# A change to a kernel

A Trainium2 kernel in raw Bass. Each change is traced through the code before it is run; then its result is given, and at the end why.

## The inputs

From the reference program:

~~~python
D_MODEL = 1024
BATCH = 1
SEQ = 256
DEPTH = 2
DEC_BATCH = 8
DEC_SEQ = 4
PAST_LEN = 1024
PAGE_SIZE = 128
N_AB = (DEPTH + 1) // 2
N_C = DEPTH // 2
MLA_HEADS = 8
Q_LORA = 384
KV_LORA = 256
NOPE_DIM = 64
ROPE_DIM = 32
QK_DIM = NOPE_DIM + ROPE_DIM
V_DIM = 64
ROPE_THETA = 10000.0
Q_BLOCK = 128
GLA_HEADS = 4
GLA_DK = 128
GLA_DV = 128
GLA_GATE_RANK = 16
GLA_TAU = 16.0
GLA_CHUNK = 64
S5_GROUP = 16
S5_GROUPS = D_MODEL // S5_GROUP
S5_STATE = 64
DT_MIN = 0.001
DT_MAX = 0.1
D_FF = 4 * D_MODEL
PLE_DIM = 256
EPS = 1e-6
IN_SPLITS = (Q_LORA, KV_LORA, ROPE_DIM, GLA_HEADS * GLA_DK, GLA_HEADS * GLA_DK,
             GLA_HEADS * GLA_DV, GLA_GATE_RANK, GLA_HEADS * GLA_DV)
IN_AB = sum(IN_SPLITS)
MIX_AB = MLA_HEADS * V_DIM + GLA_HEADS * GLA_DV
kernel_name = 'mla_gla_s5_hybrid_step'
~~~

The reference program's inputs, by name, type and shape:

~~~text
x_prompt: float32 [1, 256, 1024]
x_sample: float32 [8, 4, 1024]
cache_ckv: float32 [1, 80, 128, 256]
cache_kpe: float32 [1, 80, 128, 32]
state_gla: float32 [1, 8, 4, 128, 128]
state_s5_re: float32 [1, 8, 64, 64]
state_s5_im: float32 [1, 8, 64, 64]
page_table: int32 [8, 8]
p_prompt: float32 [2, 1, 256, 256]
p_sample: float32 [2, 8, 4, 256]
g_norm_ab: float32 [1, 1024]
w_in_ab: float32 [1, 1024, 2736]
g_qlat: float32 [1, 384]
w_uq: float32 [1, 384, 768]
g_kvlat: float32 [1, 256]
w_ukv: float32 [1, 256, 1024]
g_qh: float32 [1, 96]
g_kh: float32 [1, 96]
w_gla_a2: float32 [1, 16, 512]
b_gla_a: float32 [1, 512]
g_gla_o: float32 [1, 128]
w_out_ab: float32 [1, 1024, 1024]
g_norm_c: float32 [1, 1024]
s5_a_re: float32 [1, 64, 64]
s5_a_im: float32 [1, 64, 64]
s5_log_dt: float32 [1, 64]
s5_b_re: float32 [1, 64, 64, 16]
s5_b_im: float32 [1, 64, 64, 16]
s5_c_re: float32 [1, 64, 16, 64]
s5_c_im: float32 [1, 64, 16, 64]
s5_d: float32 [1, 1024]
w_glu: float32 [1, 1024, 2048]
g_norm_mlp: float32 [2, 1024]
w_up: float32 [2, 1024, 4096]
w_down: float32 [2, 4096, 1024]
g_norm_ple: float32 [2, 1024]
w_ple_gate: float32 [2, 1024, 1024]
w_ple_proj: float32 [2, 256, 1024]
~~~

## The kernel

This version passes the check below. Parts that the changes do not touch are left out, as marked.

~~~python
from contextlib import ExitStack
import numpy as np
import concourse.bass as bass
from concourse import mybir
F32 = mybir.dt.float32
I32 = mybir.dt.int32
ALU = mybir.AluOpType
ACT = mybir.ActivationFunctionType
AX = mybir.AxisListType
P = 128
D, DB = 1024, 8
TP, NS, TS = 256, 8, 4
# ... lines 13 to 16 left out
QB, KB = 3, 2
# ... lines 18 to 24 left out
SB = 32
J = TP // TS + NS
JP = TP // TS
# ... lines 28 to 32 left out
UNITS = (["cq01", "cq2kv0", "kv1x"] + ["gq0", "gq1", "gk0", "gk1", "gv0", "gv1", "gr0", "gr1"]
# ... lines 34 to 37 left out
U = {n: i for i, n in enumerate(UNITS)}
def lay(sizes):
    at, out = 0, {}
# ... lines 41 to 44 left out
CONST, NCONST = lay([("ident", 128), ("tri", 128), ("tri4", 32), ("causal", 384), ("newmask", 32),
                     ("perm", 128), ("cosN", T), ("sinN", T), ("cosC", 256), ("sinC", 256), ("page4", 4),
                     ("seqmask", 8)])
PARAM, NPARAM = lay([("g_ab", 8), ("g_mlp0", 8), ("g_ple0", 8), ("g_c", 8), ("g_mlp1", 8), ("g_ple1", 8),
# ... lines 49 to 57 left out
class Groups:
    def __init__(self):
        self.of = {}
        self.order = {"main": 0, "side": 0}
        self.freed = [0] * 8
    def add(self, name, kind, readers=1):
        n = self.order[kind]
        bank = n % 4 + (4 if kind == "side" else 0)
        self.of[name] = (kind, bank, n + 1, self.freed[bank], readers)
        self.order[kind] += 1
        self.freed[bank] += readers
def plan():
    g = Groups()
    side = lambda name, r=1: g.add(name, "side", r)
    main = lambda name, r=1: g.add(name, "main", r)
# ... lines 73 to 85 left out
        for tt in range(3):
# ... lines 87 to 102 left out
    for tt in range(2):
# ... lines 104 to 121 left out
    for tt in range(3):
# ... lines 123 to 146 left out
    main("ol0", 2)
    pairs(26, NP)
    side("mT1")
    side("mB1", 2)
    side("l1")
    main("ol1", 2)
    side("oa")
    for i in range(8):
        main(("out", i))
# ... lines 156 to 165 stand in the diff
        side(("ss", 1 + 3 * L))
        for i in range(FB):
            main(("up", L, i), 2)
        if L == 0:
            for i in range(8):
                side(("G", i), 4)
            for i in range(16):
                side(("BT", i))
        for i in range(8):
            main(("down", L, i))
        side(("ss", 2 + 3 * L))
        for i in range(8):
            main(("proj", L, i))
            main(("gate", L, i), 1)
    return g
def program(nc, ins, outs):
    g = plan()
    ctx = ExitStack()
    with ctx:
        sb = lambda name, n, dt=F32: ctx.enter_context(nc.sbuf_tensor(name, [P, n], dt))
# ... lines 186 to 188 left out
        nT = sb("nT", DB * T)
        sq = sb("sq", 4 * T)
        rs = sb("rs", T)
# ... lines 192 to 194 left out
        pT = sb("pT", 2 * T)
# ... lines 196 to 198 left out
        arena = sb("arena", NARENA)
        tmp = sb("tmp", 600)
        PS = [ctx.enter_context(nc.psum_tensor(f"ps{i}", [P, 512], F32)) for i in range(8)]
        def view(buf, offset, size, **shape):
            v = buf[:, offset:offset + size]
            if shape:
                keys = list(shape)
                v = v.rearrange("p (" + " ".join(keys) + ") -> p " + " ".join(keys), **{k: shape[k] for k in keys})
            return v
        ab = lambda name, **s: view(arena, *AB[name], **s)
        s5 = lambda name, **s: view(arena, *S5A[name], **s)
        cst = lambda name, **s: view(const, *CONST[name], **s)
        prm = lambda name, **s: view(par, *PARAM[name], **s)
        bc = lambda ap, shape: ap.broadcast_to(shape)
        h3 = view(hT, 0, DB * T, b=DB, t=T)
        n3 = view(nT, 0, DB * T, b=DB, t=T)
# ... lines 215 to 230 left out
        S = ab("S", k=NPG, b=NS, c=32)
# ... lines 232 to 253 left out
        at = kto
# ... lines 255 to 283 left out
        mix = n3
        Bre, Bim = s5("Bre", s=SB, i=4, c=32), s5("Bim", s=SB, i=4, c=32)
        Cre, Cim = s5("Cre", s=SB, i=5, c=32), s5("Cim", s=SB, i=5, c=32)
        toep = s5("toep", s=SB, i=4, c=32)
        a2 = s5("a2", f=FB, t=T)
        to0, a20, b0 = S5A["toep"][0], S5A["a2"][0], S5A["Bre"][0]
        braw = [view(arena, to0 + 512 * i, 512, s=SB, c=16) for i in range(2)]
# ... lines 291 to 308 stand in the diff
         unstack_in, out_done) = sems("const_in params_in x_in w_in lin_in p_in0 p_in1 kpe_in table_in wukT_in s5raw_in x0_in "
                                      "stack_in unstack_in out_done")
        main_ready, side_ready, sumsq_step, atto_half, cpage_used = sems("main_ready side_ready sumsq_step atto_half cpage_used")
        dve_step, act_step = sems("dve_step act_step")
        (ones_set, ga_one, qbd_zero, s5_zero, toep_zero, sq_ready, n_ready, cqn_ready, ckvn_ready, kpeg_ready, kpe_squared, kper_ready, qh_ready, kh_ready,
# ... lines 314 to 325 stand in the diff
        page_in = [sem(f"page_in{i}") for i in range(4)]
        table2_in = sem("table2_in")
        cpage_in = [sem(f"cpage_in{i}") for i in range(SLOTS)]
        evacuated = [sem(f"evacuated{i}") for i in range(8)]
        block = ctx.enter_context(nc.Block())
        def result(eng, name):
            kind, bank, n = g.of[name][:3]
            eng.wait_ge(main_ready if kind == "main" else side_ready, n)
            return PS[bank]
        def bank_of(name):
            return evacuated[g.of[name][1]]
        def copied(eng, name, n=None):
            _, bank, _, before, readers = g.of[name]
            eng.wait_ge(evacuated[bank], before + (readers if n is None else n))
        def unit_done(u):
            n = UNITS[u]
            last = {"cq01": "cq1", "cq2kv0": "ckv0", "kv1x": "ga"}.get(n)
            if last is None:
# ... lines 344 to 350 left out
                    last = ("up", int(n[2]), 2 * int(n[4:]) + 1)
                elif n[:4] == "down":
                    last = ("down", int(n[4]), int(n[6:]) // 2)
                elif n[:4] == "proj":
                    last = ("proj", int(n[4]), 7)
                elif n[:4] == "gate":
                    last = ("gate", int(n[4]), 2 * int(n[6:]) + 1)
# ... lines 358 to 363 stand in the diff
            sp.dma_start(par[:, :], ins["param"]).then_inc(params_in, 16)
            sp.dma_start(hT[:, :], ins["x"]).then_inc(x_in, 16)
            sp.dma_start(table2[0:1, :], ins["table"]).then_inc(table2_in, 16)
            def weights(lo, hi):
                for u in range(lo, hi):
                    if u >= RING:
                        sp.wait_ge(main_ready, unit_done(u - RING))
                    sp.dma_start(ring[u % RING][:, :], ins["stream"][u]).then_inc(unit_in[u % RING], 16)
            def page(n):
                return sp.value_load(table2[0:1, n:n + 1], min_val=0, max_val=POOL - 1)
            def page_pairs(lo, hi):
                for p in range(lo, hi):
                    if p >= 4:
                        sp.wait_ge(side_ready, g.of[("sc", p - 4)][2])
                    for j in range(2):
                        sp.dma_start(pages[:, p % 4, j].rearrange("p k n -> p (k n)"),
                                     ins["ckvT"][bass.ds(page(2 * p + j), 1)].rearrange("o p n -> (o p) n")).then_inc(page_in[p % 4], 16)
            def value_pages(lo, hi):
                for n in range(lo, hi):
                    m = n - SLOTS
                    if m >= 0:
                        sp.wait_ge(cpage_used, m + 1 if m < 31 else m)
                    if m >= 31:
                        sp.wait_ge(main_ready, g.of["ol0"][2])
                    sp.dma_start(cpages[:, n % SLOTS], ins["ckv"][bass.ds(page(n), 1)].rearrange("o p n -> (o p) n")).then_inc(cpage_in[n % SLOTS], 16)
            first = U["up0_0"] + 1
            weights(0, first)
            sp.wait_ge(table2_in, 16)
            sp.wait_ge(main_ready, g.of["kpss"][2])
            page_pairs(0, 22)
            sp.wait_ge(gmix_ready, GH)
            copied(sp, ("su", GH - 1, 1))
            value_pages(0, SLOTS)
            page_pairs(22, 30)
# ... lines 398 to 404 stand in the diff
                pool.memset(ones[:, i * P:(i + 1) * P], v).then_inc(ones_set, 1)
            pool.memset(eps[:, :], EPS).then_inc(ones_set, 1)
            pool.memset(ga[0:32, :], 1.0).then_inc(ga_one, 1)
            pool.memset(ab("qbd"), 0.0).then_inc(qbd_zero, 1)
            pool.memset(ab("qpe"), 0.0).then_inc(qbd_zero, 1)
            pool.dma_start(table[0:1, :], ins["table"]).then_inc(table_in, 16)
            pool.wait_ge(table_in, 16)
            def page(b, k):
                return pool.value_load(table[0:1, b * NPG + k:b * NPG + k + 1], min_val=0, max_val=POOL - 1)
            for i in range(NG):
                for j in range(4):
                    pg = page(i // 2, 4 * (i % 2) + j)
                    pool.dma_start(kpe[32 * j:32 * j + 32, i, :], ins["kpeT"][bass.ds(pg, 1)].rearrange("o p k -> (o p) k")).then_inc(kpe_in, 16)
            pool.dma_start(arena[:, 0:AB["cqn"][0]], ins["wu"]).then_inc(w_in, 16)
            pool.dma_start(arena[:, So + 1024:So + 2048], ins["wukT"]).then_inc(wukT_in, 16)
            pool.dma_start(lin[0:17, :], ins["lin"]).then_inc(lin_in, 16)
            pool.dma_start(pT[:, :], ins["p"][0]).then_inc(p_in0, 16)
            pool.wait_ge(ckvn_ready, 1)
            pool.dma_start(outs["ckv"], ab("ckvn")).then_inc(out_done, 16)
            copied(pool, "kpe")
            pool.dma_start(outs["kpe"], kpen[64:96, :]).then_inc(out_done, 16)
            pool.wait_ge(main_ready, g.of[("att", H - 1)][2])
            for h in range(GH + 1):
                if h >= 2:
                    copied(pool, ("su", h - 2, 0))
                    copied(pool, ("su", h - 2, 1))
                    pool.dma_start(outs["gla_s"][h - 2], s0[h % 2].rearrange("p b v -> p (b v)")).then_inc(s0_out[h % 2], 16)
                if h < GH:
                    if h >= 2:
                        pool.wait_ge(s0_out[h % 2], 16 * (h // 2))
                    pool.dma_start(s0[h % 2].rearrange("p b v -> p (b v)"), ins["s0"][h]).then_inc(s0_in[h % 2], 16)
            for h in range(GH):
                copied(pool, ("gs", h, 1))
            for h in range(GH):
                pool.dma_start(outs["gla_p"][h], st[:, h, 3]).then_inc(out_done, 16)
            copied(pool, ("su", GH - 1, 0))
            copied(pool, ("su", GH - 1, 1))
            pool.dma_start(outs["gla_s"][GH - 1], s0[(GH - 1) % 2].rearrange("p b v -> p (b v)")).then_inc(s0_out[(GH - 1) % 2], 16)
            copied(pool, "oa")
            pool.wait_ge(out_done, 16 * (2 + GH))
            for i in range(2):
                pool.wait_ge(s0_out[i], 16 * GH // 2)
            for i, n in enumerate(("b_re", "b_im")):
                pool.dma_start(arena[:, to0 + 512 * i:to0 + 512 * i + 512], ins[n]).then_inc(s5raw_in, 16)
            for i, n in enumerate(("c_re", "c_im")):
                pool.dma_start(arena[:, to0 + 1024 + 512 * i:to0 + 1536 + 512 * i], ins[n]).then_inc(s5raw_in, 16)
# ... lines 451 to 474 stand in the diff
        @block.tensor
        def _(pe):
            def bank(name):
                _, b, _, before, _ = g.of[name]
                if before:
                    pe.wait_ge(evacuated[b], before)
                return PS[b]
            def ready(ins, name):
                ins.then_inc(main_ready if g.of[name][0] == "main" else side_ready, 1)
            def unit(name):
                u = U[name]
                pe.wait_ge(unit_in[u % RING], 16 * (u // RING + 1))
                return ring[u % RING]
            def sumsq(k):
                ps = bank(("ss", k))
                for b in range(DB):
                    pe.wait_ge(sq_ready, 8 * k + b + 1)
# ... lines 492 to 496 left out
            def project(name, w, col, m, width, rhs, wait=None, base=0, off=0, blocks=DB, last=True, first=True):
# ... lines 498 to 506 left out
            def norm_wait(k):
                return lambda b: pe.wait_ge(n_ready, 8 * k + b + 1)
# ... lines 509 to 586 left out
            ident = cst("ident")
# ... lines 588 to 594 left out
            for h in range(H):
                mm = pe.matmul(ps[0:TN, h * TN:h * TN + TN], kh[0:QK, h, TP:T], qh[0:QK, h, TP:T], start=h == 0, stop=h == H - 1,
                               skip_group_check=True)
# ... lines 598 to 625 left out
            for q in range(4):
                for k in range(KB):
                    at = (q * KB + k) * 64
# ... lines 629 to 696 left out
            for h in range(GH):
# ... lines 698 to 709 left out
                for c in range(1, NCH):
                    mm = pe.matmul(ps[:, GC * c:GC * c + GC], st[:, h, c - 1], qb[:, h, GC * c:GC * c + GC], start=False, stop=c == NCH - 1,
                                   skip_group_check=True)
# ... lines 713 to 731 left out
            def weighted_values(c):
# ... lines 733 to 741 left out
                for n in range(32 * c, 32 * c + 32):
                    pe.wait_ge(cpage_in[n % SLOTS], 16 * (n // SLOTS + 1))
                    b, kk = n // NPG, n % NPG
                    for k in range(KB):
                        at = P * k + 32 * (b - 4 * c)
# ... lines 747 to 793 left out
            def s5_matrices():
                pe.wait_ge(b_copied, 16)
                pe.wait_ge(c_copied, 20)
                for i in range(8):
                    ps = bank(("G", i))
                    for s in range(4):
                        for n, (bm, cm) in enumerate(((Bre, Cre), (Bim, Cim))):
                            blk = 4 * i + s
# ... lines 802 to 804 left out
                for i in range(16):
                    ps = bank(("BT", i))
                    bm = (Bre, Bim)[i % 2]
                    for s in range(4):
                        mm = pe.transpose(ps[:, P * s:P * s + P], bm[:, 4 * (i // 2) + s].rearrange("p i c -> p (i c)"), ident)
                    ready(mm, ("BT", i))
            def ple(L):
# ... lines 812 to 814 left out
                for i in range(8):
                    project(("proj", L, i), wp, P * i, P, D, lambda k: p3[:, k], blocks=2)
                    if i % 2 == 0:
                        w = unit(f"gate{L}_{i // 2}")
                    project(("gate", L, i), w, P * (i % 2), P, 256, nk, norm_wait(2 + 3 * L) if i == 0 else None)
            mlp(0)
            ple(0)
            sumsq(3)
# ... lines 823 to 829 stand in the diff
                        blk = 2 * i + s
# ... lines 831 to 849 stand in the diff
                project(("glu_a", i), w, 0, P, 256, nk)
                project(("glu_g", i), w, P, P, 256, nk)
            mlp(1)
            ple(1)
        @block.scalar
        def _(act):
            step = [0]
            def link(ins):
                step[0] += 1
                ins.then_inc(act_step, 1)
                act.wait_ge(act_step, step[0])
            def squares(k):
                for b in range(DB):
# ... lines 863 to 870 left out
                    act.activation(sq3[:, b % 4], h3[:, b], ACT.Square).then_inc(sq_ready, 1)
# ... lines 872 to 885 left out
            act.activation(kpen[64:96, :], ps[64:96, 0:T], ACT.Copy).then_inc(bank_of("kpe"), 1)
            ps = result(act, "ga")
            act.wait_ge(ga_one, 1)
            act.activation(ga[0:16, :], ps[0:16, 0:T], ACT.Copy).then_inc(bank_of("ga"), 1)
            copied(act, "kpe")
            act.activation(sq96k[64:96], bc(kpen[64:96, :].unsqueeze(1), [32, H, T]), ACT.Square).then_inc(kpe_squared, 1)
            rsqrt(tA, "cqss", scale=1.0 / (QB * P))
            rsqrt(tB, "ckvss", scale=1.0 / (KB * P))
            for i in range(GH):
                ps = result(act, ("gq", i))
                act.activation(gq[:, i], ps[:, 0:T], ACT.Copy, scale=float(GD) ** -0.5).then_inc(bank_of(("gq", i)), 1)
# ... lines 897 to 912 left out
            for tt in range(2):
                ps = result(act, ("v", tt))
                act.activation(vtok[:, tt], ps[:, :], ACT.Copy).then_inc(bank_of(("v", tt)), 1)
            ps = result(act, "ctok")
            act.activation(ab("ctok")[0:TN, :], ps[0:TN, 0:256], ACT.Copy).then_inc(bank_of("ctok"), 1)
# ... lines 918 to 928 left out
            for h in range(H):
# ... lines 930 to 936 left out
                if h >= 2:
                    if h % 2 == 0:
                        act.wait_ge(atto_half, h // 2)
                    else:
                        act.wait_ge(main_ready, g.of[("atto", (h - 2) // 2)][2])
                act.activation(pTt[:, h % 2], ps[:, 0:384], ACT.Copy).then_inc(bank_of(("attT", h)), 1)
# ... lines 943 to 959 left out
            for h in range(GH):
                ps = result(act, ("ktok", h))
                act.activation(ktok[:, h, 0:TP], ps[:, 0:TP], ACT.Copy).then_inc(bank_of(("ktok", h)), 1)
                act.activation(ktok[0:TN, h, TP:384], ps[0:TN, TP:384], ACT.Copy).then_inc(bank_of(("ktok", h)), 1)
# ... lines 964 to 977 left out
            def weights(c):
                copied(act, f"mB{c}")
                act.activation(S[:, :, 4 * c:4 * c + 4], S[:, :, 4 * c:4 * c + 4], ACT.Exp, scale=SCALE).then_inc(p_all, 1)
                new = ab("snew")[0:TN, P * c:P * c + P]
                act.activation(new, new, ACT.Exp, scale=SCALE).then_inc(p_all, 1)
# ... lines 983 to 1003 left out
            act.wait_ge(out_done, 16 * (2 + GH))
            act.activation(cf(0), prm("log_dt"), ACT.Exp).then_inc(s5_exp, 1)
# ... lines 1006 to 1008 left out
            act.activation(cf(4), cf(1), ACT.Exp).then_inc(s5_sin, 1)
            act.activation(cf(5), cf(2), ACT.Sin).then_inc(s5_sin, 1)
            act.activation(cf(6), cf(2), ACT.Sin, scale=0.5).then_inc(s5_sin, 1)
            table_with_exp_and_ln()
            act.wait_ge(s5_zero, 1)
            for e in range(4):
# ... lines 1015 to 1018 left out
                for r, dst in enumerate((Bre, Bim)):
                    for half in range(2):
                        lo = 64 * half
                        act.activation(dst[lo:lo + 64, :, 3 - e, 16 * half:16 * half + 16], src[r][lo:lo + 64], ACT.Copy).then_inc(b_copied, 1)
            for e in range(5):
# ... lines 1024 to 1027 left out
                for r, dst in enumerate((Cre, Cim)):
                    for half in range(2):
                        lo = 64 * half
                        act.activation(dst[lo:lo + 64, :, e, 16 * half:16 * half + 16], src[r][lo:lo + 64], ACT.Copy,
# ... lines 1032 to 1035 left out
            for i in range(8):
                ps = result(act, ("G", i))
                copied(act, ("G", i), 2)
                for k in (2, 3):
                    act.activation(toep[32 * k:32 * k + 32, 4 * i:4 * i + 4, k:4], ps[0:32, :].rearrange("p (s i c) -> p s i c", s=4, i=4)[:, :, 0:4 - k],
                                   ACT.Copy).then_inc(bank_of(("G", i)), 1)
            for i in range(0, 16, 2):
                ps = result(act, ("BT", i))
                act.activation(Bre[:, 2 * i:2 * i + 4].rearrange("p s i c -> p (s i c)"), ps[:, :], ACT.Copy).then_inc(bank_of(("BT", i)), 1)
            squares(2)
            rsqrt(rs[:, :], ("ss", 2))
# ... lines 1047 to 1060 stand in the diff
            rsqrt(rs[:, :], ("ss", 4))
            for i in range(FB):
                relu(1, i)
            squares(5)
            rsqrt(rs[:, :], ("ss", 5))
            gates(16, [("gate", 1, i) for i in range(8)])
        @block.vector
        def _(dve):
            step = [0]
            V = nc.vector
            def link(ins):
                step[0] += 1
                ins.then_inc(dve_step, 1)
                dve.wait_ge(dve_step, step[0])
            def norm(k, gain):
                copied(dve, ("ss", k))
                for b in range(DB):
# ... lines 1078 to 1081 left out
                    V.scalar_tensor_tensor(o, x, gain[:, b:b + 1], r, ALU.mult, ALU.mult).then_inc(n_ready, 1)
# ... lines 1083 to 1085 left out
            for i in range(3):
                ps = result(dve, f"cq{i}")
                copied(dve, f"cq{i}", 1)
                V.tensor_scalar(cqn[:, i], ps[:, 0:T], prm("g_qlat")[:, i:i + 1], None, ALU.mult).then_inc(bank_of(f"cq{i}"), 1)
            for i in range(2):
                ps = result(dve, f"ckv{i}")
                copied(dve, f"ckv{i}", 1)
                V.tensor_scalar(ckvn[:, i], ps[:, 0:T], prm("g_kvlat")[:, i:i + 1], None, ALU.mult).then_inc(bank_of(f"ckv{i}"), 1)
            for name, n, x, done in (("cqss", QB, cqn, cqn_ready), ("ckvss", KB, ckvn, ckvn_ready)):
                copied(dve, name)
                V.tensor_tensor(x, x, bc((tA if n == QB else tB).unsqueeze(1), [P, n, T]), ALU.mult).then_inc(done, 1)
# ... lines 1097 to 1107 left out
            V.tensor_scalar(ab("kpe"), ab("kpe"), prm("g_kpe"), None, ALU.mult).then_inc(ckpe_scaled, 1)
            dve.wait_ge(ckpe_scaled, 1)
            kpc = ab("kpe", c=4, b=2, n=256)
            for c in range(4):
# ... lines 1112 to 1114 left out
                V.tensor_tensor(krt[:, c % 2], ps[:, :].rearrange("p (b n) -> p b n", b=2), bc(cst("sinC").unsqueeze(1), [P, 2, 256]), ALU.mult).then_inc(bank_of(("krotc", c)), 1)
                link(V.tensor_tensor(kpc[:, c], kpc[:, c], bc(cst("cosC").unsqueeze(1), [P, 2, 256]), ALU.mult))
                copied(dve, ("krotc", c))
                V.tensor_tensor(kpc[:, c], kpc[:, c], krt[:, c % 2], ALU.add).then_inc(ckpe_ready, 1)
# ... lines 1119 to 1124 left out
            for h in range(H):
                ps = result(dve, ("q", h))
                copied(dve, ("q", h), 1)
                V.tensor_scalar(qh[0:QK, h], ps[0:QK, 0:T], prm("g_qh")[0:QK], None, ALU.mult).then_inc(bank_of(("q", h)), 1)
            copied(dve, "kpe")
            V.tensor_scalar(kh[64:96, 0], kpen[64:96, :], prm("g_kh")[64:96], None, ALU.mult).then_inc(kpeg_ready, 1)
            for h in range(H):
                ps = result(dve, ("k", h))
                copied(dve, ("k", h), 1)
                V.tensor_scalar(kh[0:NOPE, h], ps[0:NOPE, 0:T], prm("g_kh")[0:NOPE], None, ALU.mult).then_inc(bank_of(("k", h)), 1)
# ... lines 1135 to 1154 left out
            V.tensor_tensor(kh[64:96], r96[64:96], bc(tB[64:96].unsqueeze(1), [32, H, T]), ALU.mult).then_inc(kh_ready, 1)
# ... lines 1156 to 1168 left out
            for h in range(H):
                V.tensor_tensor(snew[0:TN, :, h], ps[0:TN, TN * h:TN * h + TN].rearrange("p (b t) -> p b t", t=TS), nm, ALU.add).then_inc(bank_of("snew"), 1)
            def key_sums(lo, hi):
                for p in range(lo, hi):
                    b, k = p // 4, 2 * (p % 4)
                    for j in range(2):
                        copied(dve, ("ke", p, j))
                        V.tensor_reduce(ssq[:, (k + j) * NS + b], ksq[:, j], AX.X, ALU.add).then_inc(ksum_ready, 1)
                    ps = result(dve, ("sc", p))
                    V.tensor_copy(S[:, k:k + 2, b], ps[:, 0:64].rearrange("p (j c) -> p j c", j=2)).then_inc(bank_of(("sc", p)), 1)
            for h in range(H):
                o = 32 * (h % 2)
                ps = result(dve, ("att", h))
                if h >= 2:
                    dve.wait_ge(side_ready, g.of[("attT", h - 2)][2])
                V.tensor_tensor(patt[:, h % 2], ps[:, 0:384], cst("causal"), ALU.add).then_inc(bank_of(("att", h)), 1)
# ... lines 1185 to 1197 left out
            for tt in range(3):
# ... lines 1199 to 1204 left out
                V.tensor_tensor(lgs[0:m, tt], lgmin[0:m, tt], lgs[0:m, tt], ALU.subtract).then_inc(lg_ready, 1)
# ... lines 1206 to 1225 left out
            for h in range(GH):
                ps = result(dve, ("gatt", h))
                V.tensor_tensor(attm[:, h, 0:TP].rearrange("p (c t) -> p c t", c=2), ps[:, 0:TP].rearrange("p (c t) -> p c t", c=2),
                                bc(cst("tri").unsqueeze(1), [P, 2, P]), ALU.mult).then_inc(bank_of(("gatt", h)), 1)
                V.tensor_tensor(attm[0:TN, h, TP:T], ps[0:TN, TP:T], cst("tri4")[0:TN], ALU.mult).then_inc(bank_of(("gatt", h)), 1)
            key_sums(13, 14)
            for h in range(GH):
                for c in range(NCH):
                    name = ("gs", h, c % 2)
                    ps = result(dve, name)
                    add = ps[:, P * (c // 2):P * (c // 2) + P]
# ... lines 1237 to 1242 left out
            for h in range(GH):
                if h >= 1:
                    dve.wait_ge(side_ready, g.of[("su", h - 1, 1)][2])
                V.tensor_tensor(vmask[0:TN], bc(gv[0:TN, 2, GD * h:GD * h + GD].unsqueeze(1), [TN, NS, GD]),
                                bc(cst("seqmask")[0:TN].unsqueeze(2), [TN, NS, GD]), ALU.mult).then_inc(vmask_ready, 1)
                ps = result(dve, ("go", h))
                copied(dve, ("go", h), 1)
                V.tensor_scalar(ogt[:, h], ps[:, 0:T], prm("g_o"), None, ALU.mult).then_inc(bank_of(("go", h)), 1)
# ... lines 1251 to 1256 left out
                for c in range(2):
                    ps = result(dve, ("su", h, c))
                    V.tensor_tensor(s0[h % 2][:, 4 * c:4 * c + 4], s0[h % 2][:, 4 * c:4 * c + 4], ps[:, :].rearrange("p (b v) -> p b v", v=GD),
                                    ALU.add).then_inc(bank_of(("su", h, c)), 1)
            def four(x, c):
                return x[:, :, 4 * c:4 * c + 4]
            def key_squares(c):
# ... lines 1264 to 1266 left out
                ss = ssq.rearrange("p (k b) h -> p k b h", b=NS)
                kp = kpss.rearrange("p (k b) -> p k b", b=NS)
                V.tensor_tensor(four(ss, c), four(ss, c), bc(four(kp, c).unsqueeze(3), [P, NPG, 4, H]), ALU.add).then_inc(ssq_ready, 1)
# ... lines 1270 to 1279 left out
            def maxima(c):
                ps = result(dve, f"mT{c}")
                V.tensor_reduce(stat[:, c:c + 1], ps[:, 0:P], AX.X, ALU.max).then_inc(bank_of(f"mT{c}"), 1)
                copied(dve, f"mT{c}")
                V.tensor_scalar(diag[:, P * c:P * c + P], cst("ident"), stat[:, c:c + 1], None, ALU.mult).then_inc(diag_ready, 1)
            def less_maxima(c):
                ps = result(dve, f"mB{c}")
                Sc = four(S, c).rearrange("p k b c -> p k (b c)")
                V.tensor_tensor(Sc, Sc, bc(ps[:, 0:P].unsqueeze(1), [P, NPG, P]), ALU.subtract).then_inc(bank_of(f"mB{c}"), 1)
                new = ab("snew")[0:TN, P * c:P * c + P]
                V.tensor_tensor(new, new, ps[0:TN, 0:P], ALU.subtract).then_inc(bank_of(f"mB{c}"), 1)
# ... lines 1291 to 1317 left out
            def add_to_h(names):
                for i, n in enumerate(names):
                    ps = result(dve, n)
                    V.tensor_tensor(h3[:, i], h3[:, i], ps[:, 0:T], ALU.add).then_inc(bank_of(n), 1)
# ... lines 1322 to 1326 left out
            def gated(base, values, gates, permuted=False):
                for i in range(8):
# ... lines 1329 to 1338 left out
                    V.tensor_tensor(h, h, x, ALU.add).then_inc(h_gated, 1)
            add_to_h([("out", i) for i in range(8)])
            norm(1, prm("g_mlp0"))
            def s5_prepare():
# ... lines 1343 to 1356 left out
                V.tensor_scalar(cf(2), cf(2), 3.1415925, -3.1415925, ALU.min, ALU.max).then_inc(s5_angle, 1)
# ... lines 1358 to 1385 left out
                def cmul(out, x, cr, ci, done):
                    cr, ci = (bc(c.unsqueeze(2), [P, SB, 16]) for c in (cr, ci))
# ... lines 1388 to 1392 left out
                    V.tensor_tensor(out[1], t16[0], t16[1], ALU.add).then_inc(done, 1)
# ... lines 1394 to 1402 left out
                V.tensor_copy(t0[:, 0:1], cf(0)[:, 0:1]).then_inc(c_power, 1)
# ... lines 1404 to 1409 left out
                    cmul((cur, braw)[e % 2], craw if e == 1 else (cur, braw)[1 - e % 2], lr, li, c_power)
                    up(0, range(10 + 2 * e, 12 + 2 * e))
            s5_prepare()
            up(0, range(20, FB))
            dve.wait_ge(toep_zero, 1)
            for i in range(8):
                ps = result(dve, ("G", i))
# ... lines 1417 to 1422 stand in the diff
            add_to_h([("down", 0, i) for i in range(8)])
# ... lines 1424 to 1454 stand in the diff
            up(1, range(FB))
            add_to_h([("down", 1, i) for i in range(8)])
            norm(5, prm("g_ple1"))
            gated(16, [("proj", 1, i) for i in range(8)], [("gate", 1, i) for i in range(8)])
def constants():
    c = np.zeros((P, NCONST), np.float32)
    def put(name, rows, a):
        at, n = CONST[name]
        c[rows, at:at + n] = a
    p = np.arange(P)
    put("ident", slice(None), np.eye(P))
    put("tri", slice(None), (p[:, None] <= p[None, :]) & (p[:, None] // GC == p[None, :] // GC))
    q = np.arange(TN)
    same = (q[:, None] // TS == q[None, :] // TS) & (q[:, None] <= q[None, :])
    put("tri4", slice(0, TN), same)
    put("newmask", slice(0, TN), np.where(same, 0.0, NEG))
# ... lines 1471 to 1492 left out
def arrays(a):
# ... lines 1494 to 1503 left out
    at = np.cumsum([0, 384, 256, 32, 512, 512, 512, 16, 512])
# ... lines 1505 to 1538 left out
    put("s5_d", np.tile(a["s5_d"][0].reshape(SB, 32).T, (4, 1)))
# ... lines 1540 to 1542 left out
    x = np.concatenate([a["x_prompt"][0], a["x_sample"].reshape(TN, D)], 0)
    ukv = a["w_ukv"][0].reshape(256, H, NOPE + VD)
    wu = [blocks(a["w_uq"][0]), blocks(np.ascontiguousarray(ukv[:, :, :NOPE]).reshape(256, 512)), blocks(np.ascontiguousarray(ukv[:, :, NOPE:]).reshape(256, 512))]
    pool = a["cache_ckv"].shape[1]
    states = lambda w: w.reshape(SB, P, 16).transpose(1, 0, 2).reshape(P, -1)
    r = {
        "const": constants(), "param": par, "x": blocks(x.T), "stream": np.stack(stream),
        "table": a["page_table"].reshape(1, -1),
        "wu": np.concatenate(wu, 1),
        "p": np.stack([blocks(np.concatenate([a["p_prompt"][i][0], a["p_sample"][i].reshape(TN, -1)], 0).T) for i in range(2)]),
        "kpeT": a["cache_kpe"][0].transpose(0, 2, 1),
        "ckvT": a["cache_ckv"][0].reshape(pool, PAGE, KB, P).transpose(0, 3, 2, 1).reshape(pool, P, KB * PAGE),
        "ckv": a["cache_ckv"][0],
        "lin": np.concatenate([a["w_gla_a2"][0], a["b_gla_a"]], 0),
        "wukT": ukv[:, :, :NOPE].reshape(256, 4, P).transpose(2, 1, 0).reshape(P, -1),
# ... lines 1558 to 1564 stand in the diff
        "s5_p": (P, 64), "s5_s": (P, 512)}
def kernel(**inputs):
    import concourse.bacc as bacc
    from concourse.bass_utils import run_bass_kernel_spmd
    nc = bacc.Bacc("TRN2", target_bir_lowering=False, num_devices=1)
    data = arrays(inputs)
    ins = {k: nc.dram_tensor(f"in_{k}", v.shape, mybir.dt.from_np(v.dtype), kind="ExternalInput").ap() for k, v in data.items()}
    outs = {k: nc.dram_tensor(f"out_{k}", s, F32, kind="ExternalOutput").ap() for k, s in OUTS.items()}
    program(nc, ins, outs)
    got = run_bass_kernel_spmd(nc, [{f"in_{k}": v for k, v in data.items()}], core_ids=[0]).results[0]
    got = {k: np.asarray(got[f"out_{k}"]) for k in OUTS}
    def tokens(m, b):
        return m.reshape(-1, b, T).transpose(2, 1, 0).reshape(T, -1)
    y, ckv, kpe = tokens(got["y"], DB), tokens(got["ckv"], KB), got["kpe"].T
# ... lines 1579 to 1585 left out
~~~

## The check

Each version is built for the chip and then run in the instruction-level simulator with its race detector on. The run must end, and the outputs must be finite and agree with the reference within bounds. A version can fail by a data race, a semaphore race, a deadlock, NaN or inf, wrong values, a read of memory that it has not written, or a refusal by the build. The simulator fills memory that was never written with NaN and refuses most reads of bytes that still belong to an earlier tile.

## Change 1, to the kernel above

~~~diff
--- before.py
+++ after.py
@@ -156,10 +156,12 @@
     for L in range(2):
         if L == 1:
             side(("ss", 3))
-            for i in range(16):
-                main(("v5", i))
-            for i in range(8):
-                main(("y5", i))
+            for i in range(-3, 8):
+                for j in range(2):
+                    if i + 3 < 8:
+                        main(("v5", 2 * i + 6 + j), 4)
+                if i >= 0:
+                    main(("y5", i))
             for i in range(8):
                 main(("glu_a", i))
                 main(("glu_g", i))
@@ -291,18 +293,23 @@
         craw = [view(arena, to0 + 1024 + 512 * i, 512, s=SB, c=16) for i in range(2)]
         cur = [view(arena, to0 + 2048 + 512 * i, 512, s=SB, c=16) for i in range(2)]
         t16 = [view(arena, to0 + 3072 + 512 * i, 512, s=SB, c=16) for i in range(2)]
-        vb = view(arena, a20, J * 64, j=J, r=2, s=SB)
-        ustk = view(arena, a20 + J * 64, SB * J, s=SB, j=J)
-        X = view(arena, b0, 2 * SB * J, r=2, s=SB, j=J)
+        ustk = view(arena, a20, SB * J, s=SB, j=J)
+        to = a20 + SB * J
+        rcos, rsin, mag = (view(arena, to + SB * JP * i, SB * JP, s=SB, j=JP) for i in range(3))
+        rt = [view(arena, to + SB * JP * 2 + 1024 * i, 1024) for i in range(2)]
+        vs0 = to + 3 * SB * JP
+        vs = view(arena, vs0, 512, r=2, s=SB, b=NS)
+        fin0 = vs0 + 512
+        fin = view(arena, fin0, 64, r=2, s=SB)
+        X = view(arena, b0, 2 * SB * 128, r=2, s=SB, j=128)
+        x0v = view(pT, 0, 512, r=2, s=SB, b=NS)
+        zq = [view(nT, 512 * i, 512, r=2, s=4, j=JP) for i in range(2)]
+        zs = [view(nT, 1024 + 512 * i, 512, r=2, s=4, j=JP) for i in range(2)]
+        zt = view(tmp, 0, 512, r=2, s=4, j=JP)
+        pq = [view(sq, 512 * i, 512, r=2, s=4, j=JP) for i in range(2)]
+        xt = view(sq, 0, 1024, o=2, r=2, s=SB, b=NS)
         coef = s5("coef")
         cf = lambda i: coef[:, 32 * i:32 * (i + 1)]
-        xs0 = a20 + J * 64 + SB * J
-        fin0 = xs0 + 512 + 1024
-        prod = view(arena, fin0 + 64, 128, o=2, r=2, s=SB)
-        fin = view(arena, fin0, 64, r=2, s=SB)
-        part = view(arena, fin0 + 192, 64, r=2, s=SB)
-        xs = view(arena, a20 + J * 64 + SB * J, 512, r=2, s=SB, b=NS)
-        xt = view(arena, a20 + J * 64 + SB * J + 512, 1024, o=2, r=2, s=SB, b=NS)
         def sems(names):
             return [sem(n) for n in names.split()]
         (const_in, params_in, x_in, w_in, lin_in, p_in0, p_in1, kpe_in, table_in, wukT_in, s5raw_in, x0_in, stack_in,
@@ -314,12 +321,12 @@
          qbd_ready, qpe_ready, negmax_ready, p_exp, p_ready, softplus_ready, lg_ready, diff_ready, decay_ready, gla_ready,
          vmask_ready, gmix_ready, ckpe_squared, ckpe_scaled, ckpe_ready, m_ready, diag_ready, p_all, states_ready, ksum_ready, ssq_ready, kfactor_ready,
          gate_exp, h_gated, s5_exp, s5_sin, s5_lambda, s5_angle, b_power, c_power, b_copied, c_copied, pow_done, x_start, scan_ready,
-         y_ready, gelu_ready, final_ready, cpow_used) = sems(
+         pool_step, rotation_ready, turned_back, toep_d, x_ready) = sems(
             "ones_set ga_one qbd_zero s5_zero toep_zero sq_ready n_ready cqn_ready ckvn_ready kpeg_ready kpe_squared kper_ready qh_ready kh_ready "
             "qbd_ready qpe_ready negmax_ready p_exp p_ready softplus_ready lg_ready diff_ready decay_ready gla_ready "
             "vmask_ready gmix_ready ckpe_squared ckpe_scaled ckpe_ready m_ready diag_ready p_all states_ready ksum_ready ssq_ready kfactor_ready "
             "gate_exp h_gated s5_exp s5_sin s5_lambda s5_angle b_power c_power b_copied c_copied pow_done x_start scan_ready "
-            "y_ready gelu_ready final_ready cpow_used")
+            "pool_step rotation_ready turned_back toep_d x_ready")
         unit_in = [sem(f"unit_in{i}") for i in range(RING)]
         s0_in = [sem(f"s0_in{i}") for i in range(2)]
         s0_out = [sem(f"s0_out{i}") for i in range(2)]
@@ -358,6 +365,16 @@
                 else:
                     last = ("glu_g", int(n[3:]))
             return g.of[last][2]
+        def stack(eng, tokens):
+            for i in tokens:
+                for q in range(4):
+                    eng.dma_start(ustk[32 * i:32 * i + 32].rearrange("p (b q) j -> p b q j", q=4)[:, :, q],
+                                  n3[32 * q:32 * q + 32, :, i * J:(i + 1) * J]).then_inc(stack_in, 16)
+        def unstack(eng, tokens):
+            for i in tokens:
+                for q in range(4):
+                    eng.dma_start(n3[32 * q:32 * q + 32, :, i * J:(i + 1) * J],
+                                  ustk[32 * i:32 * i + 32].rearrange("p (b q) j -> p b q j", q=4)[:, :, q]).then_inc(unstack_in, 16)
         @block.sync
         def _(sp):
             sp.dma_start(const[:, :], ins["const"]).then_inc(const_in, 16)
@@ -398,7 +415,13 @@
             value_pages(SLOTS, 32)
             page_pairs(30, NP)
             value_pages(32, NS * NPG)
-            weights(first, len(UNITS))
+            weights(first, U["glu4"] + 1)
+            sp.wait_ge(n_ready, 32)
+            stack(sp, range(2))
+            for i in range(8):
+                copied(sp, ("y5", i))
+            unstack(sp, range(2))
+            weights(U["glu4"] + 1, len(UNITS))
         @block.gpsimd
         def _(pool):
             for i, v in enumerate((1.0 / 1024, 1.0 / 96, 1.0 / 128, 1.0)):
@@ -451,24 +474,61 @@
             pool.memset(arena[:, b0:to0], 0.0).then_inc(s5_zero, 1)
             pool.wait_ge(c_copied, 20)
             pool.memset(arena[:, to0:to0 + SB * 128], 0.0).then_inc(toep_zero, 1)
+            for i in range(8):
+                pool.wait_ge(main_ready, g.of[("down", 0, i)][2])
+            step = [0]
+            def link(ins):
+                step[0] += 1
+                ins.then_inc(pool_step, 1)
+                pool.wait_ge(pool_step, step[0])
+            tt = lambda o, x, y, op: link(pool.tensor_tensor(o, x, y, op))
+            small = [rt[i][:, 0:32] for i in range(2)]
+            def squared(out, x):
+                tt(small[0], x[0], x[0], ALU.mult)
+                tt(small[1], x[1], x[1], ALU.mult)
+                tt(out[0], small[0], small[1], ALU.subtract)
+                tt(small[0], x[0], x[1], ALU.mult)
+                tt(out[1], small[0], small[0], ALU.add)
+            power = [(cf(0), cf(1)), (cf(2), cf(3))]
+            squared(power[0], (cf(6), cf(5)))
+            squared(power[1], power[0])
+            for _ in range(2):
+                tt(cf(4), cf(4), cf(4), ALU.mult)
+            link(pool.memset(rcos[:, :, 0:1], 1.0))
+            link(pool.memset(rsin[:, :, 0:1], 0.0))
+            n, at = 1, 1
+            while n < JP:
+                pr, pi = (bc(x.unsqueeze(2), [P, SB, n]) for x in power[at])
+                a, b = (rt[i][:, 0:SB * n].rearrange("p (s n) -> p s n", n=n) for i in range(2))
+                for out, cr, ci, op in ((rcos, pr, pi, ALU.subtract), (rsin, pi, pr, ALU.add)):
+                    tt(a, rcos[:, :, 0:n], cr, ALU.mult)
+                    tt(b, rsin[:, :, 0:n], ci, ALU.mult)
+                    tt(out[:, :, n:2 * n], a, b, op)
+                n *= 2
+                if n < JP:
+                    squared(power[1 - at], power[at])
+                at = 1 - at
+            link(pool.tensor_copy(mag, bc(cf(4).unsqueeze(2), [P, SB, JP])))
+            pool.memset(mag[:, :, 0:1], 0.0).then_inc(rotation_ready, 1)
             pool.wait_ge(main_ready, g.of[("proj", 0, 7)][2])
+            pool.dma_start(pT[:, 0:512], ins["x0"]).then_inc(x0_in, 16)
+            for i in range(8):
+                blk = slice(4 * i, 4 * i + 4)
+                pool.wait_ge(scan_ready, i + 1)
+                if i == 0:
+                    pool.wait_ge(sq_ready, 32)
+                    copied(pool, ("ss", 3))
+                z = zs[i % 2]
+                pool.tensor_tensor(pq[0], z, bc(rcos[:, blk].unsqueeze(1), [P, 2, 4, JP]), ALU.mult)
+                pool.memset(X[:, :, blk, 0:1], 0.0)
+                link(pool.tensor_tensor(pq[1], z, bc(rsin[:, blk].unsqueeze(1), [P, 2, 4, JP]), ALU.mult))
+                pool.tensor_tensor(X[:, 0, blk, 1:JP + 1], pq[0][:, 0], pq[1][:, 1], ALU.subtract)
+                link(pool.tensor_tensor(X[:, 1, blk, 1:JP + 1], pq[0][:, 1], pq[1][:, 0], ALU.add))
+                pool.tensor_copy(fin[:, :, blk], X[:, :, blk, JP]).then_inc(turned_back, 1)
+            pool.wait_ge(states_ready, 1)
+            pool.dma_start(outs["s5_p"], arena[:, fin0:fin0 + 64]).then_inc(out_done, 16)
+            pool.dma_start(outs["s5_s"], arena[:, vs0:vs0 + 512]).then_inc(out_done, 16)
             pool.dma_start(pT[:, :], ins["p"][1]).then_inc(p_in1, 16)
-            pool.wait_ge(n_ready, 32)
-            for i in range(4):
-                for q in range(4):
-                    pool.dma_start(ustk[32 * i:32 * i + 32].rearrange("p (b q) j -> p b q j", q=4)[:, :, q],
-                                   n3[32 * q:32 * q + 32, :, i * J:(i + 1) * J]).then_inc(stack_in, 16)
-            pool.wait_ge(main_ready, g.of[("v5", 15)][2])
-            for r in range(2):
-                pool.dma_start(X[:, r, :, JP:J], ins["x0"][r].rearrange("p (s b) -> p s b", b=NS)).then_inc(x0_in, 16)
-            pool.wait_ge(gelu_ready, 8)
-            for i in range(4):
-                for q in range(4):
-                    pool.dma_start(n3[32 * q:32 * q + 32, :, i * J:(i + 1) * J],
-                                   ustk[32 * i:32 * i + 32].rearrange("p (b q) j -> p b q j", q=4)[:, :, q]).then_inc(unstack_in, 16)
-            pool.wait_ge(states_ready, 2)
-            pool.dma_start(outs["s5_p"], arena[:, fin0:fin0 + 64]).then_inc(out_done, 16)
-            pool.dma_start(outs["s5_s"], arena[:, xs0:xs0 + 512]).then_inc(out_done, 16)
             pool.wait_ge(h_gated, 24)
             pool.dma_start(outs["y"], hT[:, :]).then_inc(out_done, 16)
             pool.wait_ge(out_done, 16 * (2 + GH + 2 + 1))
@@ -823,7 +883,10 @@
             pe.wait_ge(stack_in, 256)
             for i in range(16):
                 copied(pe, ("BT", i))
-            for i in range(16):
+            for i in range(8):
+                copied(pe, ("G", i))
+            pe.wait_ge(toep_d, 1)
+            def inputs(i):
                 ps = bank(("v5", i))
                 for s in range(2):
                     for r, bm in enumerate((Bre, Bim)):
@@ -831,19 +894,24 @@
                         mm = pe.matmul(ps[:, (2 * s + r) * J:(2 * s + r) * J + J], bm[:, blk].rearrange("p i c -> p (i c)"), ustk[:, blk],
                                        start=s == 0 and r == 0, stop=s == 1 and r == 1, skip_group_check=True)
                 ready(mm, ("v5", i))
-            pe.wait_ge(scan_ready, 1)
-            pe.wait_ge(x0_in, 32)
-            for i in range(8):
-                copied(pe, ("G", i))
-            for i in range(8):
+            def outputs(i):
                 ps = bank(("y5", i))
+                for s in range(4):
+                    pe.matmul(ps[:, s * J:s * J + J], toep[:, 4 * i + s].rearrange("p i c -> p (i c)"), ustk[:, 4 * i + s],
+                              start=s == 0, stop=False, skip_group_check=True)
+                pe.wait_ge(x_ready, i + 1)
                 for s in range(4):
                     blk = 4 * i + s
                     o = ps[:, s * J:s * J + J]
-                    pe.matmul(o, Cre[:, blk, 1:5].rearrange("p i c -> p (i c)"), X[:, 0, blk], start=s == 0, stop=False, skip_group_check=True)
-                    pe.matmul(o, Cim[:, blk, 1:5].rearrange("p i c -> p (i c)"), X[:, 1, blk], start=False, stop=False, skip_group_check=True)
-                    mm = pe.matmul(o, toep[:, blk].rearrange("p i c -> p (i c)"), ustk[:, blk], start=False, stop=s == 3, skip_group_check=True)
+                    pe.matmul(o, Cre[:, blk, 1:5].rearrange("p i c -> p (i c)"), X[:, 0, blk, 0:J], start=False, stop=False, skip_group_check=True)
+                    mm = pe.matmul(o, Cim[:, blk, 1:5].rearrange("p i c -> p (i c)"), X[:, 1, blk, 0:J], start=False, stop=s == 3, skip_group_check=True)
                 ready(mm, ("y5", i))
+            for i in range(-3, 8):
+                if i + 3 < 8:
+                    inputs(2 * i + 6)
+                    inputs(2 * i + 7)
+                if i >= 0:
+                    outputs(i)
             pe.wait_ge(unstack_in, 256)
             for i in range(8):
                 w = unit(f"glu{i}")
@@ -1047,14 +1115,25 @@
             gates(0, [("gate", 0, i) for i in range(8)])
             squares(3)
             rsqrt(rs[:, :], ("ss", 3))
-            act.wait_ge(stack_in, 256)
-            for i in range(0, 16, 2):
+            act.wait_ge(n_ready, 32)
+            stack(act, range(2, 4))
+            act.wait_ge(x0_in, 16)
+            def sample_inputs(i):
                 ps = result(act, ("v5", i))
-                act.activation(vb[:, :, :, 2 * i:2 * i + 2].rearrange("p j r s -> p s r j"), ps[:, 0:4 * J].rearrange("p (s r j) -> p s r j", s=2, r=2),
+                act.activation(vs[:, :, 2 * i:2 * i + 2], ps[:, 0:4 * J].rearrange("p (s r j) -> p r s j", s=2, r=2)[:, :, :, JP:J],
                                ACT.Copy).then_inc(bank_of(("v5", i)), 1)
+            for i in range(-3, 8):
+                if i + 3 < 8:
+                    sample_inputs(2 * i + 6)
+                    sample_inputs(2 * i + 7)
+                if i >= 0:
+                    act.wait_ge(turned_back, i + 1)
+                    act.activation(X[:, :, 4 * i:4 * i + 4, JP:J], x0v[:, :, 4 * i:4 * i + 4], ACT.Copy).then_inc(x_ready, 1)
+                    ps = result(act, ("y5", i))
+                    act.activation(ustk[:, 4 * i:4 * i + 4], ps[:, 0:4 * J].rearrange("p (s j) -> p s j", s=4), ACT.Gelu_apprx_tanh).then_inc(bank_of(("y5", i)), 1)
             for i in range(8):
                 copied(act, ("y5", i))
-                act.activation(ustk[:, 4 * i:4 * i + 4], ustk[:, 4 * i:4 * i + 4], ACT.Gelu_apprx_tanh).then_inc(gelu_ready, 1)
+            unstack(act, range(2, 4))
             table_with_exp_and_ln()
             gates(8, [("glu_g", i) for i in range(8)])
             squares(4)
@@ -1417,6 +1496,12 @@
                 for k in (0, 1):
                     V.tensor_copy(toep[32 * k:32 * k + 32, 4 * i:4 * i + 4, k:4], ps[0:32, :].rearrange("p (s i c) -> p s i c", s=4, i=4)[:, :, 0:4 - k]
                                   ).then_inc(bank_of(("G", i)), 1)
+            for i in range(8):
+                copied(dve, ("G", i))
+            for s in range(SB):
+                t = toep[:, s].rearrange("p i c -> p (i c)")
+                w = V.scalar_tensor_tensor(t, cst("ident"), prm("s5_d")[:, s:s + 1], t, ALU.mult, ALU.add)
+            w.then_inc(toep_d, 1)
             for i in range(1, 16, 2):
                 ps = result(dve, ("BT", i))
                 V.tensor_copy(Bim[:, 2 * i - 2:2 * i + 2].rearrange("p s i c -> p (s i c)"), ps[:, :]).then_inc(bank_of(("BT", i)), 1)
@@ -1424,31 +1509,40 @@
             norm(2, prm("g_ple0"))
             gated(0, [("proj", 0, i) for i in range(8)], [("gate", 0, i) for i in range(8)])
             norm(3, prm("g_c"))
-            for i in range(1, 16, 2):
-                ps = result(dve, ("v5", i))
-                V.tensor_copy(vb[:, :, :, 2 * i:2 * i + 2].rearrange("p j r s -> p s r j"), ps[:, 0:4 * J].rearrange("p (s r j) -> p s r j", s=2, r=2)
-                              ).then_inc(bank_of(("v5", i)), 1)
+            dve.wait_ge(rotation_ready, 1)
+            dve.wait_ge(stack_in, 256)
+            for i in range(8):
+                z = zq[i % 2]
+                for j in range(2):
+                    name = ("v5", 2 * i + j)
+                    ps = result(dve, name)
+                    copied(dve, name, 1)
+                    blk = slice(4 * i + 2 * j, 4 * i + 2 * j + 2)
+                    v = ps[:, 0:4 * J].rearrange("p (s r j) -> p r s j", s=2, r=2)[:, :, :, 0:JP]
+                    two = slice(2 * j, 2 * j + 2)
+                    V.tensor_tensor(z[:, :, two], v, bc(rcos[:, blk].unsqueeze(1), [P, 2, 2, JP]), ALU.mult).then_inc(bank_of(name), 1)
+                    for r in range(2):
+                        V.tensor_tensor(zt[:, r, two], v[:, 1 - r], rsin[:, blk], ALU.mult).then_inc(bank_of(name), 1)
+                for j in range(2):
+                    copied(dve, ("v5", 2 * i + j))
+                V.tensor_tensor(z[:, 0], z[:, 0], zt[:, 0], ALU.add)
+                link(V.tensor_tensor(z[:, 1], z[:, 1], zt[:, 1], ALU.subtract))
+                if i >= 2:
+                    dve.wait_ge(turned_back, i - 1)
+                flat = lambda x: x.rearrange("p s j -> p (s j)")
+                for r in range(2):
+                    w = V.tensor_tensor_scan(flat(zs[i % 2][:, r]), flat(mag[:, 4 * i:4 * i + 4]), flat(z[:, r]), 0.0, ALU.mult, ALU.add)
+                    if r == 0:
+                        link(w)
+                w.then_inc(scan_ready, 1)
+            M = coef[:, 16 * 32:20 * 32].rearrange("p (o r s) -> p o r s", o=2, r=2)
+            dve.wait_ge(turned_back, 8)
             for i in range(12, 16):
-                copied(dve, ("v5", i))
-            M = coef[:, 16 * 32:20 * 32].rearrange("p (o r s) -> p o r s", o=2, r=2)
-            link(V.memset(X[:, :, :, 0:1], 0.0))
-            for j in range(JP):
-                link(V.tensor_tensor(prod, M, bc(X[:, :, :, j].unsqueeze(1), [P, 2, 2, SB]), ALU.mult))
-                link(V.tensor_tensor(part, prod[:, :, 0], prod[:, :, 1], ALU.add))
-                if j < JP - 1:
-                    link(V.tensor_tensor(X[:, :, :, j + 1], part, vb[:, j], ALU.add))
-                else:
-                    V.tensor_tensor(fin, part, vb[:, j], ALU.add).then_inc(states_ready, 1)
-            dve.wait_ge(x0_in, 32)
+                copied(dve, ("v5", i), 1)
             for o in range(2):
-                link(V.tensor_tensor(xt[:, o], X[:, :, :, JP:J], bc(M[:, o].unsqueeze(3), [P, 2, SB, NS]), ALU.mult))
-            link(V.tensor_tensor(xs, xt[:, :, 0], xt[:, :, 1], ALU.add))
-            V.tensor_tensor(xs, xs, vb[:, JP:J].rearrange("p b r s -> p r s b"), ALU.add).then_inc(states_ready, 1)
-            V.tensor_copy(rs[:, 0:1], rs[:, 1:2]).then_inc(scan_ready, 1)
-            for i in range(8):
-                ps = result(dve, ("y5", i))
-                link(V.tensor_tensor(ustk[:, 4 * i:4 * i + 4], ustk[:, 4 * i:4 * i + 4], bc(prm("s5_d")[:, 4 * i:4 * i + 4].unsqueeze(2), [P, 4, J]), ALU.mult))
-                V.tensor_tensor(ustk[:, 4 * i:4 * i + 4], ustk[:, 4 * i:4 * i + 4], ps[:, 0:4 * J].rearrange("p (s j) -> p s j", s=4), ALU.add).then_inc(bank_of(("y5", i)), 1)
+                link(V.tensor_tensor(xt[:, o], x0v, bc(M[:, o].unsqueeze(3), [P, 2, SB, NS]), ALU.mult))
+            link(V.tensor_tensor(vs, vs, xt[:, :, 0], ALU.add))
+            V.tensor_tensor(vs, vs, xt[:, :, 1], ALU.add).then_inc(states_ready, 1)
             gated(8, [("glu_a", i) for i in range(8)], [("glu_g", i) for i in range(8)], permuted=True)
             norm(4, prm("g_mlp1"))
             dve.wait_ge(out_done, 16 * (2 + GH + 2))
@@ -1558,7 +1652,7 @@
         "s0": a["state_gla"][0].transpose(1, 2, 0, 3).reshape(GH, P, NS * GD),
         "b_re": states(a["s5_b_re"][0]), "b_im": states(a["s5_b_im"][0]),
         "c_re": states(a["s5_c_re"][0].transpose(0, 2, 1)), "c_im": states(a["s5_c_im"][0].transpose(0, 2, 1)),
-        "x0": np.stack([a[n][0].reshape(NS, SB, P).transpose(2, 1, 0).reshape(P, -1) for n in ("state_s5_re", "state_s5_im")]),
+        "x0": np.concatenate([a[n][0].reshape(NS, SB, P).transpose(2, 1, 0).reshape(P, -1) for n in ("state_s5_re", "state_s5_im")], 1),
     }
     return {k: np.ascontiguousarray(v) for k, v in r.items()}
 OUTS = {"y": (P, DB * T), "ckv": (P, KB * T), "kpe": (32, T), "gla_p": (GH, P, GD), "gla_s": (GH, P, NS * GD),
~~~

### Trace

1. The hunks in order.
 - `plan()`: `v5` and `y5` interleave in the main order, and `v5` gets 4 readers.
 - Views: `ustk`, `rcos`, `rsin`, `mag`, `rt`, `vs`, `fin` in the `a2` area. `X` is over `Bre`/`Bim` with row 128, `x0v` in `pT`, `zq`/`zs` in `nT`, `zt` in `tmp`, `pq`/`xt` in `sq`.
 - Semaphores: `pool_step`, `rotation_ready`, `turned_back`, `toep_d`, `x_ready` replace four names.
 - `stack`/`unstack` helpers; sync issues tokens 0-1 and splits `weights` at `glu4`.
 - Pool: rotation tables, the turn back into `X`, output DMAs, the `pT` reload.
 - PE: `inputs`/`outputs`, with waits on `toep_d` and `x_ready`.
 - ACT: stack of tokens 2-3, `vs`, the `x0` part of `X`, GELU from PSUM, unstack.
 - DVE: the D diagonal in `toep`, rotation, scan, sample states.
 - `x0` becomes one concatenated array.

2. Sizes. J=72, JP=64, T=288. In the `a2` area `ustk` takes 2304, the three tables 6144, `vs` 512 and `fin` 64, giving 9024. That is 192 below FB·T=9216 if FB is 32, which the `up` ranges imply. `rt` starts at `to+4096` and fills `mag`'s 2048 exactly. `mag` is written last, after linked operations. `pq` and `xt` end at 1024 of 1152 in `sq`; `zs` ends at 2048 of 2304 in `nT`; `x0v` ends at 512 of 576 in `pT`. All fit.

3. Does `X` destroy `Bre`/`Bim` too early? Both have 128 elements per block, so `X[:,0,blk]` covers exactly `Bre[blk]` and `X[:,1,blk]` covers `Bim[blk]`. Pool writes group i after `pool.wait_ge(scan_ready, i + 1)`. The vector engine raises that after `result` of `v5` 2i and 2i+1, the only later readers of those blocks. Closed.

4. Bank order, relative numbers: v0-v5 are 0-5, v6 v7 y0 are 6-8, v8 v9 y1 are 9-11, v10 v11 y2 are 12-14, and the tail is v14 v15 y4 = 18-20, y5-y7 = 21-23.
 - y0 (8) needs v4 (4) evacuated; DVE reads v4 in trip 2, before that trip's `turned_back` wait.
 - v10 (12) needs y0, which ACT evacuates after `turned_back` 1; PE has already issued y0.
 - v15 (19) needs v12 (15), read in DVE trip 6, behind trip 5's wait for `turned_back` 4.
 - y7 (23) needs v15 (19).
 No wait points forward, since Pool needs only `scan_ready` in this loop. Readers of `v5`: one ACT, one for `rcos`, two for `rsin`, equal to 4. `copied(dve, name, 1)` puts ACT's read before DVE's, so no bank collision arises.

5. Can the sync queue block itself? It loads up to `glu4` before the stack, and a unit waits for `unit_done(u - RING)`. RING's line is left out. `weights(0, first)` already stops at `up0_0` before any page is fetched. If `out` has four units after `gr1`, a ring of four would have blocked on `out0` there, so RING is at least 5 and `glu4` waits at most for `gate0_3`. Nothing printed shows a cycle.

6. DMA counts. Sync issues 2×4 and ACT 2×4 DMAs, 16×16=256, matching `stack_in` 256; the same holds for `unstack_in`. DVE waits for `stack_in` 256 before writing `zq` over `nT`. The unstack follows all `y5` evacuations, which follow `x_ready` 8 and `turned_back` 8, hence the last `zs` read. Each DMA waits on the full total, as the Trainium skill's DMA page requires for data landed. Closed.

7. Rotation arithmetic. `power[1]` is e^{4iθ} if `cf(6)`, `cf(5)` hold cos and sin; the lines that set them are partly left out. n=1 uses e^{4iθ}, n=2 its square, up to n=32 filling 32:64. z0=v0·cos+v1·sin and z1=v1·cos−v0·sin. The scan decays by `mag`, zero at j=0 of each block, so the flat scan restarts per block. Turning back gives z0·cos−z1·sin and z1·cos+z0·sin in `X` 1..64. `fin` takes index 64 before ACT replaces 64..71. Values agree with the old recurrence.

8. Pool reads of its own results. `pq[0]` and the `X` memset have no increment, but the next multiply is linked. The GPSIMD page says an instruction completes when all eight cores have finished, and each core takes its instructions in turn. So the link covers the earlier ones. `zs[i % 2]` is rewritten at trip i only after `turned_back` i−1, which means trip i−2 is done. Closed.

9. `toep`: DVE waits for all four `G` evacuations, adds the diagonal and raises `toep_d`; PE waits for it. `start=s == 0` clears the bank once, and later columns overwrite then accumulate. Operands have at most three free dimensions and only one PSUM input. Closed.

10. `pT`, first write: `pool.dma_start(pT[:, 0:512], ins["x0"])` comes after `proj` 0,7, so the old `p` is consumed. ACT waits for `x0_in` 16. DVE's read of `x0v` follows `copied(dve, ("v5", i), 1)`, behind ACT's wait. Closed.

11. `pT`, second write: what orders `pool.dma_start(pT[:, :], ins["p"][1])` after every reader of `x0v`? Readers are DVE's `xt` products and ACT's eight copies `act.activation(X[:, :, 4 * i:4 * i + 4, JP:J], x0v[...])`. Before that DMA Pool waits only for `states_ready` 1, then issues the two output DMAs without a wait. DVE raises `states_ready` after `turned_back` 8 and ACT's first-reader evacuations of v12..v15. ACT makes the last of those, `sample_inputs(15)`, in its trip i=4, before copy 4.
 - Copies 0-3 precede it, so they are ordered.
 - Copies 4, 5, 6 and 7 follow it and signal only `x_ready`, on which only PE waits.

12. Does another path cover them? Pool's `turned_back` does not depend on ACT in trips 4-7. DVE evacuates no `y5` and waits for none before `states_ready`. DVE's last `v5` read needs v15, whose bank predecessor is v12; v14 needs y2. Neither needs copy 4. `copied(sp, ("y5", i))` is on another queue. Copy 7 even has to wait for PE to finish y5 6 and for its GELU, while DVE needs four short operations from `turned_back` 8 to `states_ready`. The ACT read of `pT` and the DMA write of `pT` are unordered. The old version put `x0` into `X` by DMA, so `pT` had no such reader.

13. Remaining places. `fin` and `vs` are stored after `states_ready`, with `fin` ordered through `turned_back` 8. `xt` over `pq` follows `turned_back` 8. Pool's first `pq` write waits for `sq_ready` 32 and `copied(pool, ("ss", 3))`. The host `x0` layout (r, s, b) matches `x0v`. No further fault is found.

14. Weighing. The arithmetic, banks and counts hold. The one fault is the reload of `pT` against ACT's copies 4-7. On a typical schedule the copies may finish before the DMA lands, so values may be right, yet no semaphore chain orders the two accesses. A race detector should report it; if it judged only by actual overlap in time, the version could pass. The forecast is a data race on `pT`.

Verdict before the run: it fails with a data race (chance of passing: 14 in 100).

### Result

The version failed with a data race.

~~~text
RaceCondition: Single-core race (core 0)
WRITE(pT) without proper synchronization with prior op READ(pT) which is Activation instruction #382, but this WRITE is only synchronized with Activation instructions through #381. The current op is SDMA packets on SWDGE queue 0 (qPoolDynamic) engines 0,1,2,3,4,5,6,7,8,9,10,11,12,13,14,15 (#90 on engine 0).
Prior Instruction I-7742 : ACT Activation wait:S[turned_back]>=5 out=[dt.float32@arena_set+2112:[[32736, 128], [4096, 2], [128, 4], [1, 8]]] in=[dt.float32@pT_set+128:[[576, 128], [256, 2], [1, 32]], 0, 1, 0] func=ActivationFunctionType.Copy  update:S[x_ready]++1
Current Instruction I-3337 :  PL DMACopy out=[dt.float32@pT_set:[[576, 128], [1, 576]]] in=[dt.float32@in_p_set+73728:[[576, 128], [1, 576]]] queue=qPoolDynamic mode=Copy oob_is_err=True cce_op=AluOpType.bypass single_packet=False ant_dge_precooked=False  update:S[p_in1]+=16
~~~

## Trying a fix

Step 11 found this fault. READ #382, at `pT_set+128`, waits `turned_back` 5, so it is `x0v` copy 4; #381 is `sample_inputs(15)`. The WRITE is the `p_in1` reload. Pool must wait for `x_ready` 8 directly before it, which covers all eight copies.

~~~diff
--- before.py
+++ after.py
@@ -529,4 +529,5 @@
             pool.dma_start(outs["s5_p"], arena[:, fin0:fin0 + 64]).then_inc(out_done, 16)
             pool.dma_start(outs["s5_s"], arena[:, vs0:vs0 + 512]).then_inc(out_done, 16)
+            pool.wait_ge(x_ready, 8)
             pool.dma_start(pT[:, :], ins["p"][1]).then_inc(p_in1, 16)
             pool.wait_ge(h_gated, 24)
~~~

`x_ready` rises once per ACT copy and ends at 8, so the reload follows all eight reads; the DVE reads are already behind `states_ready`. No cycle arises: copy 7 needs `turned_back` 8 and the GELU of `y5` 6, both independent of `p_in1`, which the second `ple` likely needs only later. The remaining risk is a fault that the stop hid in the unstack, the `glu` units or the second layer's reuse of `a2`. Chance of passing: 86 in 100.

The patched version passed the check.

The run confirms that `pool.wait_ge(x_ready, 8)` cures the fault; the patched version was not run on a chip. "Directly before it" is narrower than the fault requires: the same wait anywhere between Pool's loop and the reload gives the order. The forecast's "likely needs only later" rests on left-out `ple` lines.

## Why change 1 failed

The Trainium skill's page on the architecture says that engines run in parallel and synchronise only through semaphores, so an overwrite needs a chain from every reader. Before the change the wait for `proj` 0,7 gave that chain, since `pT` held only p.

A chip has the same missing order. If the DMA lands first, p values enter `X` as sample states and y is wrong. How often that would happen is not run.

The trace in hindsight. Steps 11 and 12 decided it. Step 12 is false where it says "Pool's `turned_back` does not depend on ACT in trips 4-7". `turned_back` 8 needs `scan_ready` 8, which needs `copied(dve, name, 1)` for v5 15, signalled by ACT in trip 4. That signal still precedes copy 4, so the race stands.

Step 4 is inexact where it says that Pool needs only `scan_ready` in this loop: in trip 0 Pool also waits for `sq_ready` 32 and `copied(pool, ("ss", 3))`, as step 13 says. Both come from work before the loop, so no wait points forward.

Step 6 is inexact where it says "Each DMA waits on the full total": it is PE and DVE that wait for the full counts, not the DMAs.

Step 5 rests on the unprinted RING and unit order, step 3 on the unprinted placing of `Bim` behind `Bre`, and step 7 on lines for `cf(5)` and `cf(6)` that are only partly printed. The run settles step 14's doubt: the race is reported. The trace named no second fault, and the patched version passed with one added wait.

To carry over. When a buffer that is later overwritten gains a new reader, follow the waits before the overwrite back to that reader's last read, trip by trip. A result semaphore can cover the earlier trips and leave the later ones unordered.
